# A change to a kernel

A Trainium2 kernel in raw Bass. Each change is traced through the code before it is run; then its result is given, and at the end why.

## The inputs

From the reference program:

~~~python
D_MODEL = 1024
BATCH = 1
SEQ = 256
DEPTH = 1
DEC_BATCH = 8
DEC_SEQ = 1
PAST_LEN = 1024
PAGE_SIZE = 128
GDN_HEADS = 8
GDN_DK = 128
GDN_DV = 128
CONV_WIDTH = 4
GDN_CHUNK = 64
GDN_QK_W = GDN_HEADS * GDN_DK
GDN_V_W = GDN_HEADS * GDN_DV
CONV_DIM = 2 * GDN_QK_W + GDN_V_W
MLA_HEADS = 8
Q_LORA = 512
KV_LORA = 512
QK_NOPE = 128
QK_ROPE = 64
V_HEAD = 128
MLA_V_W = MLA_HEADS * V_HEAD
ROPE_THETA = 10000.0
Q_BLOCK = 128
ATTN_SCALE = (QK_NOPE + QK_ROPE) ** -0.5
N_EXPERTS = 32
TOP_K = 4
D_EXPERT = 1024
SWIGLU_LIMIT = 7.0
SWIGLU_ALPHA = 1.702
EXPERT_BLOCK = 128
NORM_EPS = 1e-6
IN_SIZES = (CONV_DIM, GDN_V_W, GDN_HEADS, GDN_HEADS, Q_LORA, KV_LORA, QK_ROPE, D_MODEL, D_MODEL)
IN_COLS = CONV_DIM + GDN_V_W + 2 * GDN_HEADS + Q_LORA + KV_LORA + QK_ROPE + 2 * D_MODEL
kernel_name = 'hybrid_gdn_mla_moe_adaln_step'
~~~

The reference program's inputs, by name, type and shape:

~~~text
x_prompt: float32 [1, 256, 1024]
x_sample: float32 [8, 1, 1024]
c_prompt: float32 [1, 1024]
c_sample: float32 [8, 1024]
cache_kv: float32 [1, 80, 128, 512]
cache_pe: float32 [1, 80, 128, 64]
state_ssm: float32 [1, 8, 8, 128, 128]
state_conv: float32 [1, 8, 3, 3072]
page_table: int32 [8, 8]
norm_mix_w: float32 [1, 1024]
norm_ffn_w: float32 [1, 1024]
w_ada: float32 [1, 1024, 6144]
b_ada: float32 [1, 6144]
w_in: float32 [1, 1024, 7248]
conv_w: float32 [1, 3072, 4]
A_log: float32 [1, 8]
dt_bias: float32 [1, 8]
gdn_norm_w: float32 [1, 128]
w_o_gdn: float32 [1, 1024, 1024]
q_norm_w: float32 [1, 512]
kv_norm_w: float32 [1, 512]
w_uq: float32 [1, 512, 1536]
w_uk: float32 [1, 8, 512, 128]
w_uv: float32 [1, 8, 512, 128]
w_o_mla: float32 [1, 1024, 1024]
w_out: float32 [1, 1024, 1024]
w_router: float32 [1, 1024, 32]
b_router: float32 [1, 32]
w_gu: float32 [1, 32, 1024, 2048]
b_gu: float32 [1, 32, 2048]
w_dn: float32 [1, 32, 1024, 1024]
b_dn: float32 [1, 32, 1024]
w_ada_final: float32 [1024, 2048]
b_ada_final: float32 [2048]
norm_final_w: float32 [1024]
~~~

## The kernel

This version passes the check below. Parts that the changes do not touch are left out, as marked.

~~~python
from contextlib import ExitStack
import numpy as np
import concourse.bass as bass
from concourse import mybir
F32 = mybir.dt.float32
I32 = mybir.dt.int32
ALU = mybir.AluOpType
ACT = mybir.ActivationFunctionType
AX = mybir.AxisListType.X
AXY = mybir.AxisListType.XY
P = 128
D = 1024
# ... lines 13 to 15 left out
T = NPR + NSA
H = 8
CONVT = 3 * H
RING = 6
SLOTS = RING + 2
# ... lines 21 to 28 left out
NE = 32
SLOT = 64
NJ = 48
NJ1 = NJ + 1
NX = NJ1 - NE
# ... lines 34 to 36 left out
MOD_PRE = 10
# ... lines 38 to 41 left out
MOD_GDN = 3
# ... lines 43 to 56 left out
C_IOTA = C_PERM + P
C_J = C_IOTA + SLOT
# ... lines 59 to 69 left out
S_DT = S_ALOG + 8
# ... lines 71 to 92 left out
def build_program(nc, t):
    ctx = ExitStack()
    with ctx:
# ... lines 96 to 114 left out
        banks = ctx.enter_context(nc.psum_tensor("banks", [P, 8, 512], F32))
        bank = [banks[:, i, :] for i in range(8)]
        ident = con[:, C_ID:C_ID + P]
# ... lines 118 to 120 left out
        before = con[:, C_STR:C_STR + P]
# ... lines 122 to 130 left out
        def cut(reg, at, *shape):
# ... lines 132 to 134 left out
            v = reg[:, at:at + n]
# ... lines 136 to 221 left out
        rr = cut(regA, 1706, 3, NJ1)
        gg = cut(regA, 1853, 3, NJ1)
        self_ = cut(regA, 2000, 3, SLOT)
        selg = cut(regA, 2192, 3, 2, SLOT)
        selT = cut(regA, 2576, T)
# ... lines 227 to 235 left out
        gtok = cut(regA, 2840, 512)
        hg = cut(regA, 3352, 4, P)
        gmn = cut(regA, 3864, 512)
        upc = cut(regA, 4376, 512)
        sgm = cut(regA, 4888, 512)
        act_ = cut(regA, 5400, 512)
        pick = cut(regA, 5912, SLOT)
        owner = cut(regA, 5976, NJ1)
        e1h = owner[:, NE:NJ1]
        actT = cut(regC, 9700, 4, P)
        slots = [r[:, :] for r in ring] + [cut(regC, 3072, CH), low[:, SMALL_AT + S_WSM:SMALL_AT + S_WSM + CH]]
        ytok = cut(regC, 7512, 512)
# ... lines 248 to 265 left out
        slot_in = [sem(f"slot_in{i}") for i in range(SLOTS)]
# ... lines 267 to 301 left out
        def once(name):
            for line, steps in once_steps.items():
                if name in steps:
                    return stage(line), steps.index(name) + 1
# ... lines 306 to 326 left out
        for i in range(2):
            used[OG + i] = (stage("out_ready"), 4 * (i + 1))
            used[GA + i] = (stage("out_ready"), 8 + 4 * (i + 1))
            used[GB + i] = (stage("out_ready"), 16 + 4 * (i + 1))
            used[OM + i] = (stage("out_ready"), 24 + 4 * (i + 1))
            used[WO + i] = (stage("out_ready"), 32 + 4 * (i + 1))
        arrive = {}
        count = [0] * RING
        for n in range(NCH):
            count[n % RING] += 16 * (PAGES if n in KV_OF else 1)
            arrive[n] = count[n % RING]
        moe_base = count + [0] * (SLOTS - RING)
        def weights(pe, n):
            pe.wait_ge(slot_in[n % RING], arrive[n])
            return ring[n % RING][:, :].rearrange("p (k c) -> p k c", c=512)
        pe_mm = nc.tensor.matmul
        def doubling(c, lv, g):
            return (c * (LEVELS - 1) + lv - 1) * 2 + g + 1
        def updated(c, lv, g, w):
            return c * (4 * (LEVELS - 1) + 2) + 4 * lv + 2 * g + w + 1
        def masked(c, lv, g):
            return (c * (LEVELS - 1) + lv) * 2 + g + 1
        def chunk_k(n, m, k):
            return ring[n % RING][:, k * 512 + m * P:k * 512 + (m + 1) * P]
        moe_read = sem("moe_read")
        gu_ready = sem("gu_ready")
        sel_new = sem("sel_new")
        selg_new = sem("selg_new")
        gathered = sem("gathered")
        gtok_copied = sem("gtok_copied")
        g_turned = sem("g_turned")
        hg_ready = sem("hg_ready")
        selT_turned = sem("selT_turned")
        selT_copied = sem("selT_copied")
        gmin_ready = sem("gmin_ready")
        sig_ready = sem("sig_ready")
        act_ready = sem("act_ready")
        a_turned = sem("a_turned")
        actT_ready = sem("actT_ready")
        ytok_copied = sem("ytok_copied")
        scattered = sem("scattered")
        acc_added = sem("acc_added")
        moe_line = sem("moe_line")
        wgu = t["w_gu"].rearrange("e (p k) n -> e p (k n)", p=P)
        wdn = t["w_dn"].rearrange("e (c p r) n -> e c p (r n)", c=2, p=P)
        SROW = slice(64, 64 + NSA)
        GROW = slice(64, 64 + NSA + 1)
        tok_tiles = ((0, slice(0, P)), (1, slice(0, P)), (2, SROW))
        HALF = D // 2
        GROUP = 4
        GROUPS = (NE - 4) // GROUP
        ROUNDS = 6 * NE // SLOTS
        assert SLOTS * ROUNDS == 6 * NE and 6 * GROUP % SLOTS == 0 and GROUP * GROUPS == NE - 4
        SCATTER_BANKS = (6, 2, 4, 6)
        LAST_BANKS = (0, 2, 4, 0)
        last_order = [q + 4 * y for q in range(4) for y in range(2)]
# ... lines 383 to 397 stand in the diff
                    src = wgu[bass.ds(e, 1), :, CH * c:CH * (c + 1)].rearrange("a p n -> p (a n)")
                    sp.dma_start(slots[s], src).then_inc(slot_in[s], 16)
                else:
                    src = wdn[bass.ds(e, 1), c - 4, :, :].rearrange("a p n -> p (a n)")
                    sp.dma_start(slots[s], src).then_inc(slot_in[s], 16)
            for c in range(RING):
                sp.wait_ge(*used[NCH - RING + c])
                load(c, 0, c)
            sp.wait_ge(ytok_copied, 1)
            for y in range(2):
                sp.dma_start(ytok[SLOT * y:SLOT * y + NE, :],
                             t["biases"][:, y:y + 1, 2 * HALF:3 * HALF].rearrange("e a n -> e (a n)")).then_inc(stage("rest_in"), 16)
            for u in range(2):
                sp.dma_start(brow[NE * u:NE * (u + 1), :].rearrange("e (h n) -> e h n", h=2),
                             t["biases"][:, :, HALF * u:HALF * (u + 1)]).then_inc(stage("rest_in"), 16)
            sp.wait_ge(ss_ready, 2)
            load(0, 1, RING)
            sp.wait_ge(stage("h2_turned"), 6)
            load(1, 1, RING + 1)
            for c in range(2, 6):
                sp.wait_ge(moe_read, c - 1)
                load(c, 1, (6 + c) % SLOTS)
            with sp.Fori(0, GROUPS) as g:
                for r in range(GROUP):
# ... lines 422 to 431 stand in the diff
                    with sp.If(j < K):
                        e = sp.value_load(items[0:1, bass.ds(j + 1, 1)], min_val=0, max_val=NE - 1)
                        for c in range(6):
                            sp.wait_ge(moe_read, j * 6 + (c - 5))
                            load(c, e, c)
        def moe_tensor(pe, more_gates, more_selections, more_products):
            def gather_tile(i, r, first):
                for y in range(2):
                    mm = pe_mm(bank[2][SLOT * y:SLOT * (y + 1), :], lhsT=self_[r, i, :],
                               rhs=h2tok[r, i, 4 * y:4 * y + 4, :].rearrange("p k c -> p (k c)"),
                               start=first, stop=(i == 1), skip_group_check=True)
                return mm
            def gather_prompt():
                for i in range(2):
                    mm = gather_tile(i, slice(0, P), False)
                mm.then_inc(gathered, 1)
            def turn_gathered(first, last):
                for q in range(first, last):
                    mm = pe.transpose(bank[3][:, P * q:P * (q + 1)], gtok[:, P * q:P * (q + 1)], ident)
                return mm
            def scatter(at):
                pe.wait_ge(ytok_copied, at(1, 1))
                pe.wait_ge(selT_copied, at(1, 1))
                for q in range(4):
                    b = SCATTER_BANKS[q]
                    if q == 3:
                        pe.wait_ge(acc_added, at(4, 2))
                    for y in range(2):
                        r = slice(SLOT * y, SLOT * (y + 1))
                        mm = pe_mm(bank[b + y][:, 0:T], lhsT=ytok[r, P * q:P * (q + 1)], rhs=selT[r, :], start=True, stop=True)
                    mm.then_inc(scattered, 1)
            pe.wait_ge(sel_new, 1)
            gather_tile(2, GROW, True)
            gather_prompt()
            more_gates()
# ... lines 467 to 473 stand in the diff
                    pe.wait_ge(slot_in[s], landed)
                    for kk in range(2):
                        k = 2 * c + kk
                        weights_k = slots[s][:, 2048 * kk:2048 * (kk + 1)]
                        for x in range(4):
                            mm = pe_mm(bank[x // 2][SLOT * (x % 2):SLOT * (x % 2 + 1), :],
                                       lhsT=hg[:, k % 4, SLOT * (k // 4):SLOT * (k // 4 + 1)],
                                       rhs=weights_k[:, HALF * x:HALF * (x + 1)],
                                       start=(k == 0), stop=False, skip_group_check=True)
# ... lines 483 to 494 stand in the diff
                    mm = pe_mm(bank[u][SLOT * y:SLOT * (y + 1), :], lhsT=pick[NE * u:NE * (u + 1), :],
# ... lines 496 to 517 stand in the diff
                    if m == 0:
                        pe.wait_ge(actT_ready, at(2, 1))
                    if m == 2:
                        pe.wait_ge(actT_ready, at(2, 2))
                    for y in range(2):
                        mm = pe_mm(bank[5][SLOT * y:SLOT * (y + 1), :], lhsT=actT[:, m % 4, SLOT * (m // 4):SLOT * (m // 4 + 1)],
                                   rhs=slots[s][:, D * (m % 4) + HALF * y:D * (m % 4) + HALF * (y + 1)],
# ... lines 525 to 533 stand in the diff
                     [(i % SLOTS, g * (16 * 6 * GROUP // SLOTS) + (moe_base[i % SLOTS] + 16 * (i // SLOTS + 1))) for i in n])
            def further(j):
                item(lambda m, a: j * m + a, [(c, j * 16 + (moe_base[c] + 16 * (ROUNDS - NE + 1))) for c in range(6)])
            fixed(0)
            fixed(1)
# ... lines 539 to 546 stand in the diff
                    with pe.If(j < K):
                        further(j)
            pe.wait_ge(ytok_copied, K + 1)
            pe.wait_ge(selT_copied, K + 1)
            for q in range(4):
                if q == 3:
                    pe.wait_ge(stage("x2_ready"), 2)
                for y in range(2):
                    r = slice(SLOT * y, SLOT * (y + 1))
                    mm = pe_mm(bank[LAST_BANKS[q] + y][:, 0:T], lhsT=ytok[r, P * q:P * (q + 1)], rhs=selT[r, :], start=True, stop=True)
                mm.then_inc(scattered, 1)
        def moe_scalar(act):
            A = nc.scalar.activation
            act.wait_ge(gathered, 1)
            A(gtok[:, :], bank[2][:, :], ACT.Copy).then_inc(gtok_copied, 1)
            act.wait_ge(g_turned, 1)
            A(hg[:, :, :], bank[3][:, :].rearrange("p (q s) -> p q s", q=4), ACT.Copy).then_inc(hg_ready, 1)
            def item(j):
                act.wait_ge(gmin_ready, j + 1)
                A(sgm[:, :], gmn[:, :], ACT.Sigmoid, scale=1.702).then_inc(sig_ready, 1)
                act.wait_ge(gathered, j + 2)
                A(gtok[:, :], bank[2][:, :], ACT.Copy).then_inc(gtok_copied, 1)
                act.wait_ge(selT_turned, j + 1)
                A(selT[:, :], bank[6][:, 0:T], ACT.Copy).then_inc(selT_copied, 1)
                for y in range(2):
                    act.wait_ge(a_turned, j * 2 + (y + 1))
                    A(actT[:, 2 * y:2 * y + 2, :], bank[4 - 2 * y][:, 256 * y:256 * (y + 1)].rearrange("p (q s) -> p q s", q=2),
                      ACT.Copy).then_inc(actT_ready, 1)
                act.wait_ge(g_turned, j + 2)
# ... lines 576 to 582 stand in the diff
            iota = con[:, C_IOTA:C_IOTA + SLOT]
            dve.wait_ge(acc_added, 1)
            def choose(col):
                for i, r in tok_tiles:
                    ins = V.tensor_scalar(self_[r, i, :], iota[r, :], rr[r, i, col], None, ALU.is_equal)
                return ins
            def add(j):
                for q in range(4):
                    b = SCATTER_BANKS[q]
                    dve.wait_ge(scattered, j * 4 + (q + 1))
                    pair = acc[:, q::4, :]
# ... lines 594 to 614 stand in the diff
                after(V.tensor_scalar(upc[:, :], bank[1][:, :], 7.0, -7.0, ALU.min, ALU.max))
                after(V.scalar_tensor_tensor(upc[:, :], upc[:, :], 1.0, gmn[:, :], ALU.add, ALU.mult))
# ... lines 617 to 624 stand in the diff
        @block.sync
        def _(sp):
            sp.dma_start(small[:, 0:S_WSM], t["small"][:, 0:S_WSM]).then_inc(inputs_in, 16)
            sp.dma_start(small[:, S_CT:NSMALL], t["small"][:, S_CT:NSMALL]).then_inc(inputs_in, 16)
            sp.dma_start(xT[:, :, :], t["xT"]).then_inc(inputs_in, 16)
            sp.dma_start(con[:, C_ID:C_FIRST], t["con"][:, C_ID:C_FIRST]).then_inc(inputs_in, 16)
            phys = {}
            def read_pages(samples):
                for b in samples:
                    phys[b] = [sp.value_load(pages_sb[0:1, b * PAGES + i:b * PAGES + i + 1], min_val=0, max_val=NPHYS - 1) for i in range(PAGES)]
            def load_rotary(b):
                if b >= 4:
                    sp.wait_ge(stage("pe_used"), b - 3)
                for i in range(PAGES):
                    sp.dma_start(peT[b % 4][:, P * i:P * i + P], t["peT"][bass.ds(phys[b][i], 1), :, :].rearrange("a p c -> p (a c)")
                                 ).then_inc(stage(f"pe_in{b % 4}"), 16)
            for n in range(NCH):
                if n == QKV + 1:
                    sp.dma_start(small[:, S_WSM:S_CT], t["small"][:, S_WSM:S_CT]).then_inc(stage("y_stored"), 16)
                    sp.dma_start(con[:, 0:C_ID], t["con"][:, 0:C_ID]).then_inc(stage("rest_in"), 16)
                    sp.dma_start(con[:, C_FIRST:NCONST], t["con"][:, C_FIRST:NCONST]).then_inc(stage("rest_in"), 16)
                    sp.dma_start(samp[:, :, :, :], t["convT"]).then_inc(stage("rest_in"), 16)
                    sp.dma_start(pages_sb[:, :], t["pages"]).then_inc(stage("rest_in"), 16)
                if n == KV_AT[0]:
                    sp.wait_ge(stage("rest_in"), 64)
                    read_pages(range(4))
                elif n == OG + 1:
                    read_pages((4, 5))
                elif n == KV_AT[1]:
                    load_rotary(4)
                    load_rotary(5)
                elif n == GA:
                    read_pages((6, 7))
                elif n == KV_AT[2]:
                    load_rotary(6)
                    load_rotary(7)
                if n >= RING:
                    sp.wait_ge(*used[n - RING])
                    if SSM <= n - RING < SSM + 2:
                        sp.wait_ge(stage("oss_ready"), n - RING - SSM + 1)
                dst = ring[n % RING]
                if n in KV_OF:
                    b, what = KV_OF[n]
                    src = t["kvT"] if what == 0 else t["kv"]
                    if n == KV_AT[0]:
                        sp.wait_ge(stage("oss_ready"), 2)
                        sp.wait_ge(stage("ssmp_stored"), 16)
                    for i in range(PAGES):
                        sp.dma_start(dst[:, 512 * i:512 * i + 512], src[bass.ds(phys[b][i], 1), :, :].rearrange("a p c -> p (a c)")
                                     ).then_inc(slot_in[n % RING], 16)
                    if what == 0 and b < 4:
# ... lines 676 to 684 left out
            for first, last in ((0, 4), (4, 7), (7, KD)):
                sp.wait_ge(stage("modulated"), MIX_STEPS + last)
                sp.dma_start(t["o_y"][:, first:last, :], yout[:, first:last, :]).then_inc(stage("y_stored"), 16)
            sp.wait_ge(stage("y_stored"), 64)
        @block.tensor
        def _(pe):
# ... lines 691 to 709 left out
            def turn_mod(i, b, at=0):
                pe.wait_ge(mod_row, i + 1)
                pe.transpose(bank[b][:, at:at + P], mrow[:, i % 2, :], ident).then_inc(mod_turned, 1)
# ... lines 713 to 775 left out
            def spread(i):
# ... lines 777 to 779 left out
                pe_mm(bank[L2_BANKS[i % 4]][:, 0:T], lhsT=ident[r, 32 * (i % 4) + i // 4:32 * (i % 4) + i // 4 + 1].to_broadcast([4, P]),
                      rhs=rsb[r, 0, :], start=True, stop=True).then_inc(l2ss, 1)
            def spreads(first):
                for i in range(first, first + 4):
# ... lines 784 to 816 left out
            for c in range(2):
                tok = slice(c * P, (c + 1) * P)
                def products(g):
# ... lines 820 to 824 left out
                    for i in range(4):
                        h = 4 * g + i
                        mm = pe_mm(bank[b0][:, i * P:(i + 1) * P], lhsT=g_tok[:, c, h:h + 1].to_broadcast([P, P]), rhs=upto, start=True, stop=True)
                    mm.then_inc(stage("gd_prod"), 1)
                    for i in range(4):
                        h = 4 * g + i
                        pe_mm(bank[b0 + 1][:, i * P:(i + 1) * P], lhsT=beta_tok[:, c, h:h + 1].to_broadcast([P, P]), rhs=ident, start=True, stop=True)
# ... lines 832 to 859 left out
                first = MOD_PRE + MOD_GDN * c
# ... lines 861 to 863 left out
                for i in range(MOD_GDN):
                    modulate(first + i, 4 + i)
                for g in range(2):
                    turn_mod(first + g, 7, P * g)
# ... lines 868 to 870 left out
                turn_mod(first + 2, 7, P * 2)
                for lv in range(1, LEVELS - 1):
# ... lines 873 to 877 left out
                    for g in range(2):
# ... lines 879 to 886 left out
                        if lv == 1 and g == 1:
                            pe.wait_ge(mod_evac, first + MOD_GDN)
# ... lines 889 to 953 left out
            def project_z(m, first, last):
                if first == 0:
# ... lines 956 to 960 left out
                for k in range(first, last):
                    mm = pe_mm(bank[7 - m % 2][:, 0:T], lhsT=chunk_k(ZZ + m // 4, m % 4, k), rhs=hT[:, k, :], start=(k == 0), stop=(k == KD - 1))
                if last == KD:
# ... lines 964 to 998 left out
            def spread_norm(h):
# ... lines 1000 to 1002 left out
                pe_mm(bank[(0, 1, 4, 5)[h % 4]][:, 0:T], lhsT=ident[r, 32 * (h % 4) + h // 4:32 * (h % 4) + h // 4 + 1].to_broadcast([2, P]),
# ... lines 1004 to 1050 left out
            def turn_q(first, last):
                for i in range(first, last):
# ... lines 1053 to 1159 left out
            def project(first, last):
                for m in range(first, last):
# ... lines 1162 to 1288 left out
            last = sel[0:NSA, 2, :]
# ... lines 1290 to 1299 left out
            pe_mm(bank[7][0:NE, 0:1], lhsT=last, rhs=ones[0:NSA, 0:1], start=False, stop=True).then_inc(stage("route"), 1)
            def more_gates():
                pe.wait_ge(stage("sel_ready"), 2)
                for i, (a, b) in enumerate(tiles):
                    pe.transpose(bank[6][0:NE, a:b], gate[0:b - a, i, :], ident[0:b - a, 0:b - a])
                    pe_mm(bank[6][SLOT:SLOT + NE, a:b], lhsT=gate[0:b - a, i, :], rhs=ident[0:b - a, 0:b - a], start=True, stop=True,
                          skip_group_check=True)
                pe_mm(bank[4][SROW, 0:NE], lhsT=ident[0:NSA, 0:NSA], rhs=gate[0:NSA, 2, :], start=True, stop=True).then_inc(stage("route"), 1)
            def more_selections():
# ... lines 1309 to 1315 left out
                pe_mm(bank[5][0:NE, NPR:T], lhsT=last, rhs=before[0:NSA, 0:NSA], start=False, stop=True).then_inc(stage("route"), 1)
# ... lines 1317 to 1319 left out
            def more_products():
# ... lines 1321 to 1324 left out
                for i, (a, b) in enumerate(tiles):
                    pe_mm(bank[5][tok_tiles[i][1], NX * i:NX * (i + 1)], lhsT=m1T[0:NE, a:b], rhs=e1h[0:NE, 0:NX], start=True, stop=True)
                pe.wait_ge(selT_copied, 1)
                for i, (a, b) in enumerate(tiles):
                    mm = pe_mm(bank[4][tok_tiles[i][1], NX * i:NX * (i + 1)], lhsT=gateT[0:NE, a:b], rhs=e1h[0:NE, 0:NX], start=True, stop=True)
# ... lines 1330 to 1338 left out
        def _(act):
            line = [0]
            def link(ins):
                line[0] += 1
                ins.then_inc(act_line, 1)
# ... lines 1344 to 1347 left out
            def modulate_prompt(half):
                act.wait_ge(stage("normed"), 9 + 4 * half)
                for k in (4 * half, 4 * half + 1):
                    A(hT[:, k, 0:NPR], hT[:, k, 0:NPR], ACT.Identity, scale=modA[:, k, 0:1], bias=mod[:, k, 0:1]).then_inc(stage("modulated"), 1)
            def root(out, sums, scale):
                return A(out, sums, ACT.Sqrt, scale=scale, bias=con[:, C_EPS:C_EPS + 1])
# ... lines 1354 to 1367 left out
            def sample_sigmoid(part):
                act.wait_ge(stage("conv_s"), part + 1)
                r = QK_V[part]
                A(smt[:, 1, r, :], smt[:, 0, r, :], ACT.Sigmoid).then_inc(once(("qk_sig", "v_sig")[part])[0], 1)
            act.wait_ge(stage("rest_in"), 64)
            for m in range(CONVT + 1):
# ... lines 1374 to 1383 left out
                if m >= 1:
# ... lines 1385 to 1387 left out
                    A(sigb[:, (m - 1) % 2, 0:NPR], qkvT[:, m - 1, 0:NPR], ACT.Sigmoid).then_inc(sig_done, 1)
# ... lines 1389 to 1392 left out
                if m == 3:
                    act.wait_ge(stage("ab_copied"), 1)
                    A(beta_tok[:, :, :], gsc[:, 0, :, :], ACT.Sigmoid).then_inc(ab_act, 1)
# ... lines 1396 to 1400 left out
                if m == 2 * H + 4:
                    act.wait_ge(l2ss, 2)
                    A(rsb[:, 0, :], bank[5][:, 0:T], ACT.Sqrt, scale=1.0, bias=con[:, C_EPS:C_EPS + 1]).then_inc(root_ready, 1)
# ... lines 1404 to 1407 left out
            link(A(gsc[:, 2, :, :], gsc[:, 2, :, :], ACT.Exp, scale=-1.0))
# ... lines 1409 to 1414 left out
            def decay(n):
                for i in range(decays[0], decays[0] + n):
# ... lines 1417 to 1420 left out
                    S = ssm_view[g][:, r // NSA, r % NSA, :]
                    ins = A(S, S, ACT.Copy, scale=egB[:, i:i + 1])
                    if r == 31:
                        ins.then_inc(stage("decayed"), 1)
# ... lines 1425 to 1430 left out
            def scaled_copy(out, b, columns):
                for i in range(4):
                    s = slice(i * P, (i + 1) * P)
                    ins = A(out[:, s], bank[b][:, s], ACT.Copy, scale=columns[:, i:i + 1])
                return ins
# ... lines 1436 to 1440 left out
            for c in range(2):
                for g in range(2):
                    b0 = 4 - 4 * g
                    act.wait_ge(stage("gd_prod"), 4 * c + 2 * g + 1)
                    for i in range(4):
                        s = slice(i * P, (i + 1) * P)
                        ins = A(LTm[:, g, s], bank[b0][:, s], ACT.Relu, scale=-1.0, bias=gcol[:, 0, 4 * g + i:4 * g + i + 1])
                    link(ins)
                    A(Aqk[:, g, :], LTm[:, g, :], ACT.Exp, scale=-1.0).then_inc(stage("dec_done"), 1)
# ... lines 1450 to 1493 left out
            def gate_z(first, last):
                for m in range(first, last):
                    act.wait_ge(stage("z_ready"), m + 1)
                    A(zs[:, m, :], bank[7 - m % 2][:, 0:T], ACT.Sigmoid).then_inc(stage("z_sig"), 1)
# ... lines 1498 to 1504 left out
            A(ors[:, :], bank[3][:, 0:T], ACT.Sqrt, scale=1.0 / P, bias=con[:, C_EPS:C_EPS + 1]).then_inc(root_ready, 1)
# ... lines 1506 to 1542 left out
            for h in range(H + 1):
# ... lines 1544 to 1549 left out
                if h < H:
# ... lines 1551 to 1554 left out
                    A(mp[h % 2][:, 0:P], msc[h % 2][:, 0:P], ACT.Exp, bias=st[:, 2:3], scale=SCALE, accum_out=st[:, 4:5])
                    A(mp[h % 2][:, P:384], msc[h % 2][:, P:384], ACT.Exp, bias=st[:, 3:4], scale=SCALE, accum_out=st[:, 5:6]).then_inc(stage("pa_exp"), 1)
                    if h + 2 < H:
                        copy_keys(h + 2)
                if h == 0:
                    for g in range(2):
                        act.wait_ge(stage("qlat_turned"), g + 1)
                        for k in range(LORA):
                            ins = A(qlatT[:, k, :, 4 * g:4 * g + 4], bank[4 + g][:, P * k:P * (k + 1)].rearrange("p (j b) -> p b j", j=4)[:, 0:NSA, :], ACT.Copy)
                        if g == 1:
                            for i in range(2):
                                ins = A(qpeS[:, :, i:NSA:2], bank[2][:, 32 * i:32 * i + 32].rearrange("p (a b) -> p b a", a=4), ACT.Copy)
                        ins.then_inc(stage("qlat_copied"), 1)
# ... lines 1568 to 1572 left out
            def evacuate(first, last):
                for m in range(first, last):
# ... lines 1575 to 1578 left out
                    elif m < 16:
                        if m >= 10:
                            act.wait_ge(stage("gated"), m - 9)
                        A(gsig[:, m % 2, :], b, ACT.Sigmoid).then_inc(stage("gate_sig"), 1)
                    else:
                        A(gB[:, m - 16, :], b, ACT.Sigmoid).then_inc(stage("gate_sig"), 1)
            for q in range(2):
                act.wait_ge(stage("s_max"), q + 1)
                st = sstat[:, q, :]
                A(ps_[q][:, 1024:1032], ps_[q][:, 1024:1032], ACT.Exp, bias=st[:, 2:3], scale=SCALE, accum_out=st[:, 4:5])
                A(ps_[q][:, 0:1024].rearrange("p (y s) -> p y s", y=2), banks[:, 0:2, :], ACT.Exp, bias=st[:, 2:3], scale=SCALE,
# ... lines 1590 to 1601 left out
                for k in range(LORA):
                    ins = A(olat[:, k, :, 4 * q:4 * q + 4], bank[7][:, P * k:P * (k + 1)].rearrange("p (j h) -> p h j", j=4)[:, 0:H, :], ACT.Copy)
                ins.then_inc(stage("ol_copied"), 1)
# ... lines 1605 to 1620 left out
            for n, (i, y, b, r, scale) in enumerate(((0, 0, 0, slice(0, P), 0), (1, 0, 1, slice(0, P), 1), (0, 1, 2, slice(0, P), 0),
                                                     (1, 1, 3, slice(0, P), 1), (2, 0, 4, GROW, 3), (2, 1, 7, GROW, 3))):
                act.wait_ge(stage("h2_turned"), n + 1)
                A(h2tok[r, i, :, 64 * y:64 * y + 64], bank[b][r, :].rearrange("p (x k) -> p k x", k=KD), ACT.Copy,
                  scale=rsc[r, scale:scale + 1]).then_inc(stage("h2_copied"), 1)
# ... lines 1626 to 1643 left out
        def _(dve):
            line = [0]
            V = nc.vector
            def link(ins):
                line[0] += 1
                ins.then_inc(dve_line, 1)
# ... lines 1650 to 1655 left out
            def norm_scale(sc, nw, A9):
                V.scalar_tensor_tensor(A9, mod[:, sc:sc + KD, :], 1.0, small[:, nw:nw + KD].unsqueeze(2).to_broadcast([P, KD, 9]),
                                       ALU.add, ALU.mult).then_inc(stage("normed"), 1)
            def modulate_rest(half):
                r = slice(4 * half, 4 * half + 4)
                V.scalar_tensor_tensor(modA[:, r, :], mod[:, 8 + r.start:8 + r.stop, :], 1.0,
                                       small[:, S_NMIX + r.start:S_NMIX + r.stop].unsqueeze(2).to_broadcast([P, 4, 9]),
# ... lines 1663 to 1674 left out
            def mod_bias(i, b, at=0):
                dve.wait_ge(mod_turned, i + 1)
                c = 4 * MOD_AT[i]
                V.tensor_tensor(mod[:, c:c + 4, :], bank[b][:, at:at + P].rearrange("p (m c) -> p m c", c=32)[:, :, 0:9],
                                small[:, S_BADA + c:S_BADA + c + 4].unsqueeze(2).to_broadcast([P, 4, 9]),
# ... lines 1680 to 1688 left out
            def sample_conv(part):
                r = QK_V[part]
                n = r.stop - r.start
                for j in range(4):
                    dst = smt[:, 0, r, :] if j == 0 else smt[:, 1, r, :]
                    link(V.tensor_tensor(dst, samp[:, r, j, :], convw[:, r, j:j + 1].to_broadcast([P, n, NSA]), ALU.mult))
                    if j:
                        ins = V.tensor_tensor(smt[:, 0, r, :], smt[:, 0, r, :], smt[:, 1, r, :], ALU.add)
                        if j < 3:
                            link(ins)
                        else:
                            ins.then_inc(stage("conv_s"), 1)
# ... lines 1701 to 1705 left out
            for m in range(CONVT + 1):
# ... lines 1707 to 1717 left out
                if m == 2:
                    dve.wait_ge(ab_ready, 1)
                    dve.wait_ge(dve_line, line[0])
                    for i, n in ((0, P), (1, P), (2, NSA)):
                        link(V.tensor_copy(gsc[0:n, 0, i, :], bank[6][0:n, 16 * i:16 * i + 8]))
                        ins = V.tensor_tensor(gsc[0:n, 1, i, :], bank[6][0:n, 16 * i + 8:16 * i + 16], small[0:n, S_DT:S_DT + 8], ALU.add)
                        if i < 2:
                            link(ins)
                        else:
                            ins.then_inc(stage("ab_copied"), 1)
# ... lines 1728 to 1735 left out
            for i in range(2 * H):
# ... lines 1737 to 1744 left out
                if i == H - 1:
# ... lines 1746 to 1749 left out
                    V.scalar_tensor_tensor(g_tok[:, :, :], gsc[:, 1, :, :], -1.0, gcol[:, 0, :].unsqueeze(1).to_broadcast([P, 3, H]),
                                           ALU.mult, ALU.mult).then_inc(bg_done, 1)
                    dve.wait_ge(bg_done, 1)
                    V.tensor_tensor(bgm[0:NSA, :].rearrange("p (h b) -> p h b", h=H), ident[0:NSA, 0:NSA].unsqueeze(1).to_broadcast([NSA, H, NSA]),
                                    g_tok[0:NSA, 2, :].unsqueeze(2).to_broadcast([NSA, H, NSA]), ALU.mult).then_inc(stage("bgm_ready"), 1)
# ... lines 1755 to 1768 left out
            def half_row(v):
                return v.unsqueeze(1).to_broadcast([P, 4, BL])
            def col(v):
                return v.unsqueeze(2).to_broadcast([P, 4, P])
            def row(v):
                return v.unsqueeze(1).to_broadcast([P, 4, P])
            def mark(ins):
                line[0] += 1
                ins.then_inc(dve_line, 1)
# ... lines 1778 to 1780 left out
            for c in range(2):
# ... lines 1782 to 1805 left out
                first = MOD_PRE + MOD_GDN * c
                dve.wait_ge(mod_turned, first + MOD_GDN)
                V.tensor_tensor(mod[:, 4 * first:4 * (first + MOD_GDN), :],
                                bank[7][:, 0:MOD_GDN * P].rearrange("p (m c) -> p m c", c=32)[:, :, 0:9],
                                small[:, S_BADA + 4 * first:S_BADA + 4 * (first + MOD_GDN)].unsqueeze(2).to_broadcast([P, 4 * MOD_GDN, 9]),
                                ALU.add).then_inc(mod_evac, MOD_GDN)
                dve.wait_ge(stage("prep_done"), 2 * c + 2)
                for lv in range(1, LEVELS - 1):
# ... lines 1814 to 1828 left out
                    for g in range(2):
# ... lines 1830 to 1833 left out
                        else:
                            for n, (rows, cols) in enumerate(blocks):
                                ins = V.tensor_tensor(heads(XTf[rows, g, :])[:, :, cols], heads(XTc[rows, g, :]),
                                                      heads(bank[P3_BANK + g][rows, 0:G2]), ALU.subtract)
                                if n == 0:
                                    mark(ins)
                            ins.then_inc(stage("x_done"), 1)
# ... lines 1841 to 1860 left out
            own = con[:, C_OWN:C_OWN + NSA].unsqueeze(2).to_broadcast([P, NSA, P])
# ... lines 1862 to 1870 left out
            for g in range(2):
                link(V.tensor_tensor(vnr[:, g, :], bank[4][:, P * g:P * (g + 1)], ksr[:, g, :], ALU.subtract))
                link(V.tensor_scalar(vnr[:, g, :], vnr[:, g, :], betac[:, g:g + 1], None, ALU.mult))
                V.tensor_tensor(vnm[:, g, :].rearrange("p (b v) -> p b v", b=NSA), vnr[:, g, :].unsqueeze(1).to_broadcast([P, NSA, P]),
# ... lines 1875 to 1878 left out
            for u in range(8):
# ... lines 1880 to 1882 left out
                S = ssm_view[g][:, j:j + 2, 4 * y:4 * y + 4, :].rearrange("p h b v -> p h (b v)")
# ... lines 1884 to 1909 left out
            def normalise_latents(w):
                dve.wait_ge(root_ready, 4 + w)
                link(V.reciprocal(mrs[:, w, :], mrs[:, w, :]))
                for i in range(LORA):
                    v = (cqT, latT)[w][:, i, :]
                    nw = (S_NQ, S_NKV)[w] + i
                    ins = V.scalar_tensor_tensor(v, v, small[:, nw:nw + 1], mrs[:, w, :], ALU.mult, ALU.mult)
                    if i < LORA - 1:
                        link(ins)
                    else:
                        ins.then_inc(stage("lat_normed"), 1)
# ... lines 1921 to 1975 left out
            slots = con[:, C_IOTA:C_IOTA + SLOT]
# ... lines 1977 to 1979 left out
            V.memset(ytok[:, :], 0.0).then_inc(ytok_copied, 1)
# ... lines 1981 to 1986 left out
            link(V.tensor_copy(shl[:, 0:2, :], bank[2][:, 64:64 + NE].unsqueeze(1).to_broadcast([P, 2, NE])))
# ... lines 1988 to 2015 left out
            fourth = v8[:, :, 3:4].to_broadcast([P, 3, NE])
            link(V.tensor_tensor(sel[:, :, :], lg[:, :, :], fourth, ALU.is_gt))
            link(V.tensor_tensor(eqm[:, :, 16:48], lg[:, :, :], fourth, ALU.is_equal))
# ... lines 2019 to 2029 left out
            link(V.memset(selT[:, :], 0.0))
            link(V.memset(selg[:, 2, :, :], 0.0))
            link(V.memset(self_[GROW, 2, :], 1.0))
            dve.wait_ge(stage("route"), 1)
            link(V.tensor_copy(rr[:, 0:2, 0:NE], bank[5][:, 0:2 * NE].rearrange("p (i e) -> p i e", i=2)))
            link(V.tensor_copy(rr[SROW, 2, 0:NE], bank[5][SROW, 2 * NE:3 * NE]))
            def further_blocks():
# ... lines 2037 to 2041 left out
                V.tensor_tensor(gate[:, :, :], ex[:, :, :], rst[:, 3, :].unsqueeze(2).to_broadcast([P, 3, NE]), ALU.mult).then_inc(stage("sel_ready"), 1)
# ... lines 2043 to 2050 left out
                link(V.tensor_copy(selT[0:NE, :], bank[6][0:NE, 0:T]))
                V.tensor_copy(selT[SLOT:SLOT + NE, :], bank[6][SLOT:SLOT + NE, 0:T]).then_inc(selT_copied, 1)
                link(V.tensor_copy(gg[SROW, 2, 0:NE], bank[4][SROW, 0:NE]))
                link(V.tensor_copy(gg[:, 0:2, 0:NE], gate[:, 0:2, :]))
# ... lines 2055 to 2060 left out
                link(V.tensor_scalar(cntc[0:NE, 3:4], cntc[0:NE, 1:2], float(SLOT), float(1 - SLOT), ALU.mult, ALU.add))
# ... lines 2062 to 2070 left out
                for i, r in tok_tiles:
                    link(V.scalar_tensor_tensor(rr[r, i, NE:NJ1], bank[5][r, NX * i:NX * (i + 1)], -FAR, con[r, C_J64 + NE:C_J64 + NJ1],
                                                ALU.add, ALU.subtract))
                for i, r in tok_tiles:
                    ins = V.tensor_copy(gg[r, i, NE:NJ1], bank[4][r, NX * i:NX * (i + 1)])
                    if i < 2:
                        link(ins)
                    else:
                        ins.then_inc(stage("rg_copied"), 1)
                dve.wait_ge(stage("rg_copied"), 1)
                dve.wait_ge(*once("items_ready"))
            K = moe_vector(dve, further_blocks)
# ... lines 2083 to 2089 left out
            for q in range(4):
                dve.wait_ge(scattered, K * 4 + (q + 1))
# ... lines 2092 to 2107 left out
            for m in range(KD):
                V.scalar_tensor_tensor(yout[:, m, 0:NPR], xT[:, m, 0:NPR], modA2[:, m, 0:1], mrs2[:, 0:NPR],
                                       ALU.mult, ALU.mult).then_inc(stage("normed"), 1)
                if m == 0:
                    link(V.tensor_tensor(y_s, xT[:, :, NPR:T], mrs2[:, NPR:T].unsqueeze(1).to_broadcast([P, KD, NSA]), ALU.mult))
# ... lines 2113 to 2117 left out
        def _(pool):
# ... lines 2119 to 2136 left out
            nc.gpsimd.memset(acc[:, :, :], 0.0).then_inc(acc_added, 1)
# ... lines 2138 to 2146 left out
def lay_out(i):
# ... lines 2148 to 2188 left out
    con[:, C_IOTA:C_IOTA + SLOT] = np.arange(SLOT)
    con[:, C_J:C_J + NJ1] = np.arange(NJ1)
    con[:, C_J64:C_J64 + NJ1] = SLOT * np.arange(NJ1) + 1
# ... lines 2192 to 2258 left out
~~~

## The check

Each version is built for the chip and then run in the instruction-level simulator with its race detector on. The run must end, and the outputs must be finite and agree with the reference within bounds. A version can fail by a data race, a semaphore race, a deadlock, NaN or inf, wrong values, a read of memory that it has not written, or a refusal by the build. The simulator fills memory that was never written with NaN and refuses most reads of bytes that still belong to an earlier tile. The race detector takes semaphore waits and drains, with what follows from them, as order. Queue order serves between TensorE's matmuls and transposes, except in the row-tile case below; on another engine it does not order a compute instruction's write after an earlier compute instruction's read, whatever the distance. It also counts as data races, when nothing orders them, two engines on one PSUM bank and 32-partition quadrant, reads included; two matmuls from different row tiles of one tiling mode into one bank and quadrant; and two Pool instructions in which different Q7 cores both read or both write the same 16 partitions, the cores being counted from each operand's start partition. A wait on an engine's compute instruction covers its earlier compute instructions. Most reads of SBUF or PSUM bytes last written under another tensor's name are refused, padding included.

## Change 1, to the kernel above

~~~diff
--- before.py
+++ after.py
@@ -383,15 +383,6 @@
         def number_of_items(eng):
             eng.wait_ge(*once("items_ready"))
             return eng.value_load(items[0:1, 0:1], min_val=NE, max_val=NJ)
-        def for_items(eng, first, item):
-            with eng.Fori(first, NE) as j:
-                item(j)
-            K = number_of_items(eng)
-            with eng.If(K > NE):
-                with eng.Fori(NE, NJ) as j:
-                    with eng.If(j < K):
-                        item(j)
-            return K
         def moe_loads(sp):
             def load(c, e, s):
                 if c < 4:
@@ -422,10 +413,12 @@
                     for c in range(6):
                         sp.wait_ge(moe_read, g * (6 * GROUP) + (6 * (2 + r) + c - SLOTS + 1))
                         load(c, g * GROUP + (2 + r), (6 * (2 + r) + c) % SLOTS)
-            for j in range(NE - 2, NE):
-                for c in range(6):
-                    sp.wait_ge(moe_read, 6 * j + c - SLOTS + 1)
-                    load(c, j, (6 * j + c) % SLOTS)
+            n = 6 * (NE - 2)
+            for j, cs in ((NE - 2, range(4)), (NE - 1, range(4)), (NE - 2, (4, 5)), (NE - 1, (4, 5))):
+                for c in cs:
+                    sp.wait_ge(moe_read, n - SLOTS + 1)
+                    load(c, j, n % SLOTS)
+                    n += 1
             K = number_of_items(sp)
             with sp.If(K > NE):
                 with sp.Fori(NE, NJ) as j:
@@ -467,7 +460,7 @@
             pe.wait_ge(gtok_copied, 1)
             turn_gathered(0, 4).then_inc(g_turned, 1)
             more_selections()
-            def item(at, homes, first=False):
+            def gate_up(at, homes, first=False, late=False):
                 pe.wait_ge(hg_ready, at(1, 1))
                 for c in range(4):
                     s, landed = homes[c]
@@ -483,12 +476,13 @@
                     mm.then_inc(moe_read, 1)
                     if first and c == 0:
                         more_products()
-                    if c == (1 if first else 0):
+                    if c == (1 if first else 0) and not late:
                         if first:
                             pe.wait_ge(stage("rest_in"), 128)
                             pe.wait_ge(stage("rg_copied"), 1)
                         scatter(at)
-                pe.wait_ge(acc_added, at(4, 5))
+                if not late:
+                    pe.wait_ge(acc_added, at(4, 5))
                 pe.wait_ge(sel_new, at(1, 2))
                 for x in range(4):
                     u, y = x // 2, x % 2
@@ -496,22 +490,23 @@
                                rhs=brow[NE * u:NE * (u + 1), HALF * y:HALF * (y + 1)], start=False, stop=True, skip_group_check=True)
                     if y == 1:
                         mm.then_inc(gu_ready, 1)
+            def gather_next():
                 gather_tile(2, GROW, True)
                 gather_prompt()
+            def turn_selection(at):
                 pe.wait_ge(selg_new, at(1, 1))
                 for i in range(2):
                     pe.transpose(bank[6][:, P * i:P * (i + 1)], selg[:, i, :, :].rearrange("p a s -> p (a s)"), ident)
                 pe_mm(bank[6][:, NPR:T], lhsT=selg[:, 2, :, :].rearrange("p a s -> p (a s)"),
                       rhs=ident[:, SROW], start=True, stop=True).then_inc(selT_turned, 1)
-                pe.wait_ge(gtok_copied, at(1, 2))
-                turn_gathered(0, 2)
+            def turn_products(at):
                 pe.wait_ge(act_ready, at(1, 1))
                 for y in range(2):
                     for q in (2 * y, 2 * y + 1):
                         mm = pe.transpose(bank[4 - 2 * y][:, P * q:P * (q + 1)], act_[:, P * q:P * (q + 1)], ident)
                     mm.then_inc(a_turned, 1)
-                turn_gathered(2, 4).then_inc(g_turned, 1)
-                for m in range(8):
+            def down(at, homes, first, last):
+                for m in range(first, last):
                     s, landed = homes[4 + m // 4]
                     if m % 4 == 0:
                         pe.wait_ge(slot_in[s], landed)
@@ -525,9 +520,39 @@
                                    start=(m == 0), stop=(m == 7), skip_group_check=True)
                     if m % 4 == 3:
                         mm.then_inc(moe_read, 1)
+            def middle(at):
+                gather_next()
+                turn_selection(at)
+                pe.wait_ge(gtok_copied, at(1, 2))
+                turn_gathered(0, 2)
+                turn_products(at)
+                turn_gathered(2, 4).then_inc(g_turned, 1)
+            def item(at, homes, first=False):
+                gate_up(at, homes, first)
+                middle(at)
+                down(at, homes, 0, 8)
+            def homes_of(places):
+                return [(i % SLOTS, moe_base[i % SLOTS] + 16 * (i // SLOTS + 1)) for i in places]
+            def last_two():
+                j = NE - 2
+                n = 6 * j
+                one, two = (lambda m, a: m * j + a), (lambda m, a: m * (j + 1) + a)
+                homes = homes_of((n, n + 1, n + 2, n + 3, n + 8, n + 9)), homes_of((n + 4, n + 5, n + 6, n + 7, n + 10, n + 11))
+                gate_up(one, homes[0])
+                middle(one)
+                gate_up(two, homes[1], late=True)
+                down(one, homes[0], 0, 8)
+                turn_products(two)
+                scatter(two)
+                down(two, homes[1], 0, 4)
+                pe.wait_ge(acc_added, two(4, 5))
+                turn_selection(two)
+                gather_next()
+                pe.wait_ge(gtok_copied, two(1, 2))
+                turn_gathered(0, 4).then_inc(g_turned, 1)
+                down(two, homes[1], 4, 8)
             def fixed(j):
-                n = range(6 * j, 6 * j + 6)
-                item(lambda m, a: m * j + a, [(i % SLOTS, moe_base[i % SLOTS] + 16 * (i // SLOTS + 1)) for i in n], j == 0)
+                item(lambda m, a: m * j + a, homes_of(range(6 * j, 6 * j + 6)), j == 0)
             def grouped(g, r):
                 n = range(6 * (2 + r), 6 * (2 + r) + 6)
                 item(lambda m, a: g * (GROUP * m) + (m * (2 + r) + a),
@@ -539,8 +564,7 @@
             with pe.Fori(0, GROUPS) as g:
                 for r in range(GROUP):
                     grouped(g, r)
-            fixed(NE - 2)
-            fixed(NE - 1)
+            last_two()
             K = number_of_items(pe)
             with pe.If(K > NE):
                 with pe.Fori(NE, NJ) as j:
@@ -576,7 +600,44 @@
                 A(hg[:, :, :], bank[3][:, :].rearrange("p (q s) -> p q s", q=4), ACT.Copy).then_inc(hg_ready, 1)
                 act.wait_ge(moe_read, j * 6 + 6)
                 A(ytok[:, :], bank[5][:, :], ACT.Copy).then_inc(ytok_copied, 1)
-            for_items(act, 0, item)
+            def last_two():
+                j = NE - 2
+                act.wait_ge(gmin_ready, j + 1)
+                A(sgm[:, :], gmn[:, :], ACT.Sigmoid, scale=1.702).then_inc(sig_ready, 1)
+                act.wait_ge(gathered, j + 2)
+                A(gtok[:, :], bank[2][:, :], ACT.Copy).then_inc(gtok_copied, 1)
+                act.wait_ge(selT_turned, j + 1)
+                A(selT[:, :], bank[6][:, 0:T], ACT.Copy).then_inc(selT_copied, 1)
+                for y in range(2):
+                    act.wait_ge(a_turned, j * 2 + (y + 1))
+                    A(actT[:, 2 * y:2 * y + 2, :], bank[4 - 2 * y][:, 256 * y:256 * (y + 1)].rearrange("p (q s) -> p q s", q=2),
+                      ACT.Copy).then_inc(actT_ready, 1)
+                act.wait_ge(g_turned, j + 2)
+                A(hg[:, :, :], bank[3][:, :].rearrange("p (q s) -> p q s", q=4), ACT.Copy).then_inc(hg_ready, 1)
+                act.wait_ge(gmin_ready, j + 2)
+                A(sgm[:, :], gmn[:, :], ACT.Sigmoid, scale=1.702).then_inc(sig_ready, 1)
+                act.wait_ge(moe_read, 6 * NE - 2)
+                A(ytok[:, :], bank[5][:, :], ACT.Copy).then_inc(ytok_copied, 1)
+                for y in range(2):
+                    act.wait_ge(a_turned, (j + 1) * 2 + (y + 1))
+                    A(actT[:, 2 * y:2 * y + 2, :], bank[4 - 2 * y][:, 256 * y:256 * (y + 1)].rearrange("p (q s) -> p q s", q=2),
+                      ACT.Copy).then_inc(actT_ready, 1)
+                act.wait_ge(selT_turned, j + 2)
+                A(selT[:, :], bank[6][:, 0:T], ACT.Copy).then_inc(selT_copied, 1)
+                act.wait_ge(gathered, j + 3)
+                A(gtok[:, :], bank[2][:, :], ACT.Copy).then_inc(gtok_copied, 1)
+                act.wait_ge(g_turned, j + 3)
+                A(hg[:, :, :], bank[3][:, :].rearrange("p (q s) -> p q s", q=4), ACT.Copy).then_inc(hg_ready, 1)
+                act.wait_ge(moe_read, 6 * NE)
+                A(ytok[:, :], bank[5][:, :], ACT.Copy).then_inc(ytok_copied, 1)
+            with act.Fori(0, NE - 2) as j:
+                item(j)
+            last_two()
+            K = number_of_items(act)
+            with act.If(K > NE):
+                with act.Fori(NE, NJ) as j:
+                    with act.If(j < K):
+                        item(j)
         LINKS = 2
         def moe_vector(dve, further_blocks):
             V = nc.vector
@@ -594,21 +655,24 @@
                     V.tensor_tensor(pair, pair, banks[:, b:b + 2, 0:T], ALU.add).then_inc(acc_added, 1)
             choose(slice(0, 1)).then_inc(sel_new, 1)
             further_blocks()
-            def item(j):
+            def item(j, late=False):
                 n = [0]
                 def after(ins):
                     n[0] += 1
                     ins.then_inc(moe_line, 1)
                     dve.wait_ge(moe_line, j * LINKS + n[0])
+                def weigh():
+                    dve.wait_ge(selT_copied, j + 1)
+                    for i, r in tok_tiles:
+                        ins = V.tensor_scalar(selg[r, i, :, :], iota[r, :].unsqueeze(1).to_broadcast([r.stop - r.start, 2, SLOT]),
+                                              rr[r, i, bass.ds(j, 1)], gg[r, i, bass.ds(j, 1)], ALU.is_equal, ALU.mult)
+                    ins.then_inc(selg_new, 1)
                 dve.wait_ge(gathered, j + 1)
                 V.tensor_scalar(pick[0:2 * NE, :], ones[0:2 * NE, 0:SLOT], owner[0:2 * NE, bass.ds(j, 1)], None, ALU.mult)
                 choose(bass.ds(j + 1, 1)).then_inc(sel_new, 1)
-                dve.wait_ge(selT_copied, j + 1)
-                for i, r in tok_tiles:
-                    ins = V.tensor_scalar(selg[r, i, :, :], iota[r, :].unsqueeze(1).to_broadcast([r.stop - r.start, 2, SLOT]),
-                                          rr[r, i, bass.ds(j, 1)], gg[r, i, bass.ds(j, 1)], ALU.is_equal, ALU.mult)
-                ins.then_inc(selg_new, 1)
-                add(j)
+                weigh()
+                if not late:
+                    add(j)
                 dve.wait_ge(gu_ready, j * 2 + 1)
                 V.tensor_scalar(gmn[:, :], bank[0][:, :], 7.0, None, ALU.min).then_inc(gmin_ready, 1)
                 dve.wait_ge(gu_ready, j * 2 + 2)
@@ -617,8 +681,17 @@
                 dve.wait_ge(sig_ready, j + 1)
                 V.tensor_tensor(act_[:, :].rearrange("p (q n) -> p n q", q=4), upc[:, :].rearrange("p (n q) -> p n q", q=4),
                                 sgm[:, :].rearrange("p (n q) -> p n q", q=4), ALU.mult).then_inc(act_ready, 1)
+                if late:
+                    add(j)
                 assert n[0] == LINKS
-            K = for_items(dve, 0, item)
+            with dve.Fori(0, NE - 1) as j:
+                item(j)
+            item(NE - 1, True)
+            K = number_of_items(dve)
+            with dve.If(K > NE):
+                with dve.Fori(NE, NJ) as j:
+                    with dve.If(j < K):
+                        item(j)
             dve.wait_ge(acc_added, K * 4 + 1)
             return K
         ssm_view = [ring[(SSM + i) % RING][:, :].rearrange("p (h b v) -> p h b v", h=4, b=NSA) for i in range(2)]
~~~

### Trace

1. The hunks, in order.
 - `for_items` goes. Its loops are written out again in the ACT and DVE parts.
 - SP loads for j=30 and 31 are reordered: gate/up of both, then down of both. They touch `slot_in` and `moe_read`.
 - PE `item` is split into `gate_up`, `gather_next`, `turn_selection`, `turn_products`, `down` and `middle`. A flag `late` skips the scatter and one `acc_added` wait.
 - PE `last_two` replaces `fixed(30)` and `fixed(31)`. It touches banks 0-7, `a_turned`, `scattered`, `acc_added`, `actT_ready` and `moe_read`.
 - ACT gets `last_two`, which touches `gtok`, `selT`, `actT`, `hg` and `ytok`.
 - DVE `item` gains `late`, which moves `add(j)` behind `act_ready`. Its loops become 0..30, then 31 late, then the further ones.

2. SP loads. n starts at 180. Item 30 takes c0-3 at n=180..183, item 31 takes c0-3 at 184..187, item 30's c4,5 are 188,189 and item 31's are 190,191. The PE homes are (n..n+3, n+8, n+9) and (n+4..n+7, n+10, n+11), the same places. Load 188 goes to slot 4 and waits for `moe_read` 181, which frees load 180 in slot 4. Load 191 goes to slot 7 and waits for 184, the read of load 183, which used slot 7. PE reads in order one c0-3 (184), two c0-3 (188), one down (190), two down (192). The FIFO matches, and each slot is freed by its own read.

3. Slot counts for further items. Each slot has 24 loads after `moe_base`. For j=32, `further` expects `j*16 + 16*(24-32+1)` = 400 = 16·25, the next load. That agrees.

4. Does DVE item 31 stall on `weigh`? It waits for `selT_copied` 32. The first increment is from DVE setup and each ACT item adds one, so ACT item 30 brings 32. PE transposes selection 30 in `middle(one)` before `gate_up(two)`. No cycle arises, and `selg` is rewritten only after its item-30 transpose was read and copied.

5. `gate_up(two, late)` writes banks 0 and 1. DVE's reads for item 30 precede `act_ready` 31, which PE awaits in `turn_products(one)`. `pick` for item 31 precedes `sel_new` 33 = at(1,2), and its overwrite follows `gathered` 32, issued after item 30's bias matmuls. This place closes.

6. DVE buffers. `gmn` for 31 follows the DVE wait on `sig_ready` 31; `act_` for 31 follows `gu_ready` 63 and 64, which PE issues after the transposes of `act_` for 30. ACT's new `sgm` waits `gmin_ready` 32, issued by DVE after its last read of the old `sgm` and itself behind `gu_ready` 63. PE reached 63 through `hg_ready` 32, ACT reached that through `a_turned`, and PE through `act_ready` 31, so the old read has completed.

7. `down(one)` writes bank 5. The earlier scatter of item 29 used banks 4 and 5 for q=2, and `gate_up(one)` waits `acc_added` at(4,5) = 125, so all four adds are over. Its reads of `actT` wait 61·1 and 62, at(2,1) and at(2,2) with j=30. ACT's `ytok` copy waits `moe_read` 6·32-2 = 190, exactly the end of `down(one)`.

8. `turn_products(two)`. It waits `act_ready` 32 and transposes `act_` into bank 4 columns 0:256 (y=0) and bank 2 columns 256:512 (y=1), raising `a_turned` to 63 and 64. The former contents of both were copied: `down(one)` had waited `actT_ready` 62. The write itself is ordered.

9. Next on PE is `scatter(two)`. Its waits are `ytok_copied` 32 and `selT_copied` 32. Then q=0 writes banks 6,7, q=1 writes banks 2,3 columns 0:T, q=2 writes banks 4,5, and only q=3 waits, for `acc_added` 126. Has ACT read the transposes in banks 4 and 2 by then? ACT's order is
 `act.wait_ge(moe_read, 6 * NE - 2)`, the `ytok` copy with `ytok_copied` 32, then the `a_turned` waits and the copies of bank 4 and bank 2 into `actT`. The `ytok` increment that releases the scatter comes before those copies. `selT_copied` 32 was earlier still. PE waits for `actT_ready` 63 and 64 only in `down(two, 0, 4)`, after the scatter. In the old order, `down` waited for both before the next item's scatter.

10. Are the bytes or at least the banks shared? Bank 4, columns 0:256, is read by ACT for y=0, and scatter q=2 y=0 writes bank 4 columns 0:T, with T more than 256 (NPR=256 is transposed in two tiles of 128, plus the samples). All four quadrants are involved. Bank 2, columns 256:512, is read for y=1, and q=1 writes columns 0:T, touching the same bank and quadrants and a few of the same columns. The Trainium skill's PSUM page says that two engines on one bank and quadrant collide even at disjoint columns. No semaphore orders either pair.

11. Does DVE order it indirectly? `add(31)` waits `scattered`, and only q=3 waits on DVE. Neither gives ACT any order before q=1 or q=2. The race stands.

12. Bank 5 in `down(two, 0, 4)`. Scatter q=2 y=1 wrote bank 5, and DVE's add for q=2 reads banks 4:6. `down` starts on bank 5 after `actT_ready` 63 and slot 6's arrival. PE has waited only `acc_added` 126 (the q=0 add). The wait `pe.wait_ge(acc_added, two(4, 5))` comes after `down(two, 0, 4)`. ACT does not wait on DVE's q=2 add, so this is a second unordered PE-write against DVE-read.

13. Deadlock. ACT goes a_turned 64, selT_turned 32, gathered 33, g_turned 33, moe_read 192; PE issues them in that order. DVE's late add follows `act_ready` 32 and PE's `scatter(two)` follows it too, so `acc_added` 129 is reached. Nothing waits in a circle.

14. The forecast weighs two faults of one kind. The scatter of item 31 into banks 2 and 4 while ACT may still read the transposed products is met first, and `down` over bank 5 before DVE's add is second. Both are missing orders on every schedule, so the race detector should report before values are compared. Wrong numbers would only follow behind that.

Verdict before the run: it fails with a data race (chance of passing: 3 in 100).

### Result

The version failed with a data race.

~~~text
PsumBankConflict: PSUM bank conflict (core 0): PE WRITE(banks) and the earlier Activation READ(banks) both use PSUM bank 2, partitions 0-31, and nothing orders them: the earlier instruction is Activation instruction #696 and engine PE is only synchronized with Activation instructions through #694.
Prior Instruction I-6880 : ACT Activation wait:S[a_turned]>=64 out=[dt.float32@regC_set+9956:[[10240, 128], [1, 256]]] in=[dt.float32@banks_set+1280:[[4096, 128], [1, 256]], 0, 1, 0] func=ActivationFunctionType.Copy  update:S[actT_ready]++1
Current Instruction I-5767 :  PE Matmult out=[dt.float32@banks_set+1024:[[4096, 128], [1, 264]]] in=[dt.float32@regA_set+2576:[[6336, 64], [1, 264]], dt.float32@regC_set+7640:[[10240, 64], [1, 128]]] start_tensor_calc=True stop_tensor_calc=True tile_size=(64, 128) tile_position=(0, 0) 
~~~

## Trying a fix

Steps 9 and 10 found this fault: the Activation instruction is ACT's y=1 copy, `a_turned` 64, reading bank 2; the PE write, 264 columns, is `scatter(two)` q=1, y=0, ordered by no `actT_ready` wait. Step 12's bank-5 race also needs a wait.

~~~diff
--- before.py
+++ after.py
@@ -544,5 +544,7 @@
                 down(one, homes[0], 0, 8)
                 turn_products(two)
+                pe.wait_ge(actT_ready, two(2, 2))
                 scatter(two)
+                pe.wait_ge(acc_added, two(4, 4))
                 down(two, homes[1], 0, 4)
                 pe.wait_ge(acc_added, two(4, 5))
~~~

With j+1=31 the first wait is for 64, after ACT's copies from banks 4 and 2; those need only `moe_read` 190 and `a_turned` 64, both issued earlier. The second is for 128, DVE's q=2 add, before `down` reuses bank 5. That late add needs only scatters already issued, so no circle forms. The later wait for 129 still guards banks 6 and 7. What remains is a hidden fault in the reordered gathers or in left-out lines. Chance of passing: 90 in 100.

The patched version passed the check.

The run bears out that the two waits together clear the report; neither was tested alone, so the runs do not show by themselves that the bank 5 wait is needed; that rests on the code, as step 12 reads it. The patched version was not run on a chip. It cures the fault. It gives up the overlap of the scatter with ACT's copies; q=0, on banks 6 and 7, did not need that wait. The patch's account leaves out waits, among them these two: ACT's copies also follow `gmin_ready` 32, and the late add also follows `sig_ready` 32. These counts and the others left out are reached before `act_ready` 32, which PE has awaited in `turn_products(two)`, so the new waits still form no circle.

## Why change 1 failed

The deciding rule is that two engines on one PSUM bank and quadrant need an order between them, reads included. The message and the Trainium skill's PSUM page both give it. Before the change, all of `down` stood between an item's transposes and the next scatter, and its `actT_ready` waits supplied that order.

The fault matters on a chip: the page describes a collision error and wrong read data, and bank 2's columns 256:264 and bank 4's columns 0:256 could also be overwritten before ACT reads them.

The trace in hindsight. The forecast before the first run was right. Steps 9 and 10 decided it, and the bank 2 pair is the one that the message names. One false wording, step 14: "The scatter of item 31"; the call uses item 31's counts, but `ytok` and `selT` then hold item 30's products and selection. The bank 4 pair in step 10 and the second fault in step 12 follow from the code, but the message does not report them. The patched version orders both: `actT_ready` 64 before the scatter covers bank 4, and `acc_added` 128 before `down` covers bank 5. The deciding steps did not rest on left-out lines.

To carry over. When a software pipeline is reordered so that a scatter runs between PSUM transposes and the wait for their evacuation, check for each reused bank that some wait before the scatter, directly or through other waits, orders it after the other engine's read. A count which that engine raises before the read does not give that order.
